# A change to a kernel

A Trainium2 kernel in raw Bass. Each change is traced through the code before it is run; then its result is given, and at the end why.

## The inputs

From the reference program:

~~~python
D_MODEL = 2048
BATCH = 1
SEQ = 256
DEPTH = 1
DEC_BATCH = 8
DEC_SEQ = 4
PAST_LEN = 256
PAGE_SIZE = 128
HEAD_DIM = 128
N_HEADS = D_MODEL // HEAD_DIM
H_A = N_HEADS // 2
H_M = N_HEADS - H_A
W_A = H_A * HEAD_DIM
W_M = H_M * HEAD_DIM
MIX_WIDTH = W_A + W_M
QK_M = 2 * W_M
N_IN = 3 * W_A + H_A + QK_M + 2 * W_M + 2 * H_M
D_FF = 128 * ((8 * D_MODEL // 3 + 127) // 128)
CONV_W = 4
MLSTM_CHUNK = 64
Q_BLOCK = 128
EPS = 1e-6
ATTN_SCALE = HEAD_DIM ** -0.5
kernel_name = 'fox_mlstm_parallel_heads_macaron_step'
~~~

The reference program's inputs, by name, type and shape:

~~~text
x_prompt: float32 [1, 256, 2048]
x_sample: float32 [8, 4, 2048]
cache_k: float32 [1, 20, 128, 8, 128]
cache_v: float32 [1, 20, 128, 8, 128]
cache_logf: float32 [1, 20, 128, 8]
state_conv: float32 [1, 8, 3, 2048]
state_C: float32 [1, 8, 8, 128, 128]
state_n: float32 [1, 8, 8, 128]
state_m: float32 [1, 8, 8]
page_table: int32 [8, 2]
g_ffn1: float32 [1, 2048]
w1_gate: float32 [1, 2048, 5504]
w1_up: float32 [1, 2048, 5504]
w1_down: float32 [1, 5504, 2048]
g_mix: float32 [1, 2048]
w_in: float32 [1, 2048, 7192]
b_fox_f: float32 [1, 8]
b_m_i: float32 [1, 8]
b_m_f: float32 [1, 8]
conv_w: float32 [1, 4, 2048]
conv_b: float32 [1, 2048]
g_q: float32 [1, 128]
g_k: float32 [1, 128]
g_out_a: float32 [1, 8, 128]
g_out_m: float32 [1, 8, 128]
w_out: float32 [1, 2048, 2048]
g_ffn2: float32 [1, 2048]
w2_gate: float32 [1, 2048, 5504]
w2_up: float32 [1, 2048, 5504]
w2_down: float32 [1, 5504, 2048]
~~~

## The kernel

This version passes the check below. Parts that the changes do not touch are left out, as marked.

~~~python
from contextlib import ExitStack
import concourse.bass as bass
from concourse import mybir
from concourse.alu_op_type import AluOpType as ALU
F32 = mybir.dt.float32
F32R = mybir.dt.float32r
I32 = mybir.dt.int32
ACT = mybir.ActivationFunctionType
AX = mybir.AxisListType
P = 128
D = 2048
KD = D // P
TP = 256
NB = 8
TS = 4
SM = NB * TS
T = TP + SM
H = 8
HD = 128
# ... lines 20 to 36 left out
EXTS = CW - 1 + TS
# ... lines 38 to 62 left out
def build(nc, A, O):
# ... lines 64 to 66 left out
    def sem(name):
        if name not in sems:
            sems[name] = ctx.enter_context(nc.semaphore(name))
        return sems[name]
# ... lines 71 to 115 left out
    ps = ctx.enter_context(nc.psum_tensor("ps", [P, NBANK, 512], F32))
# ... lines 117 to 162 left out
    with scope_mixer:
        ya = m_("ya", [P, H, T])
        n0_rows, m0 = m_("n0_rows", [NB * H, HD]), m_("m0", [H, NB])
# ... lines 166 to 198 left out
        with scope:
# ... lines 200 to 212 left out
            r_row = l_("r_row", [H, T])
            (b_all, b_all_r), (R_all, R_all_r) = (twin("left", l_, n, [P, T]) for n in ("b_row", "R_row"))
            b_row, R_row = b_all[0:H, :], R_all[0:H, :]
            nR_parts = ym_root_parts = R_all_r, b_all_r
            nR_row, m_row = l_("nR_row", [H, T]), l_("m_row", [H, T])
            s_rows = l_("s_rows", [H, 3, SM])
# ... lines 219 to 225 left out
            n0T = l_("n0T", [P, NB * H])
# ... lines 227 to 234 left out
    bank_done, banks_free = sem("bank_done"), sem("banks_free")
# ... lines 236 to 274 left out
    def _(sp):
# ... lines 276 to 370 left out
        def values(p):
            pid = sp.value_load(pages_sb[0:1, p:p + 1], min_val=0, max_val=A["cache_v"].shape[1] - 1)
            sp.dma_start(v_page[p], A["cache_v"][0][bass.ds(pid, 1), :, :, :].rearrange("a s h d -> (a s) (h d)")
                         ).then_inc(v_loaded(p)[0], 16)
# ... lines 375 to 381 left out
        def load_pages():
# ... lines 383 to 385 left out
            for s in range(SLOTS):
                sp.wait_ge(w_hi_ready, groups["in_m"].turn * SLOTS + (s + 1))
                sp.wait_ge(w_lo_ready, groups["in_m"].turn * SLOTS + (s + 1))
                values(3 + s)
# ... lines 390 to 392 left out
            for p in range(3):
                values(p)
            for p in range(7, 10):
                sp.wait_ge(sem("sT_done"), (12, 13, 16)[p - 7])
                values(p)
            sp.wait_ge(sem("new_keys"), 1)
            for p in range(10, NB * NPG):
                if p == 14:
                    sp.wait_ge(sem("o_done"), H)
                values(p)
# ... lines 403 to 434 left out
    def _(pool):
# ... lines 436 to 443 left out
        nc.gpsimd.affine_select(out=block4[:, :].rearrange("p (b t) -> p b t", t=TS),
                                in_=ones[0:SM, 0:SM].rearrange("p (b t) -> p b t", t=TS), compare_op=ALU.is_ge,
                                fill=0.0, base=0, pattern=[[-TS, NB], [0, TS]], channel_multiplier=1)
# ... lines 447 to 449 left out
        nc.gpsimd.affine_select(out=block4[:, :].rearrange("p (b t) -> p b t", t=TS),
                                in_=block4[:, :].rearrange("p (b t) -> p b t", t=TS), compare_op=ALU.is_ge,
                                fill=0.0, base=TS - 1, pattern=[[TS, NB], [0, TS]],
# ... lines 453 to 473 left out
        for c, name in enumerate(("b_fox_f", "b_m_f", "b_m_i")):
            small(b_gates[:, c * H:(c + 1) * H], A[name].to_broadcast([P, H]))
        small(pages_sb[:, :], A["page_table"].rearrange("b n -> (b n)").unsqueeze(0))
# ... lines 477 to 508 left out
        for q in range(4):
            pool.dma_start(conv0_rows[q * SM:q * SM + 3 * NB, :].rearrange("r (c p) -> r c p", c=4),
                           A["state_conv"][0].rearrange("b r (c q p) -> (b r) c q p", q=4, p=P)[:, :, q, :]).then_inc(
                               sem("state_loaded"), 16)
        pool.dma_start(n0_rows[:, :], A["state_n"][0].rearrange("b h d -> (b h) d")).then_inc(sem("state_loaded"), 16)
        pool.dma_start(m0[:, :], A["state_m"][0].rearrange("b h -> h b")).then_inc(sem("state_loaded"), 16)
# ... lines 515 to 545 left out
        store(O["m_prompt"][0].rearrange("b h -> h b"), m_row[:, TP - 1:TP])
        store(O["m_sample"][0].rearrange("b h -> h b"),
              m_row[:, TP:T].rearrange("h (b t) -> h b t", t=TS)[:, :, TS - 1])
# ... lines 549 to 565 left out
    def _(act):
# ... lines 567 to 784 left out
        nc.scalar.activation(em_row[:, :], m_row[:, :], ACT.Exp, scale=-1.0).then_inc(sem("rows_exp"), 1)
        nc.scalar.activation(ws_row[:, 0:TP], r_row[:, 0:TP], ACT.Exp, bias=nR_row[:, TP - 1:TP]).then_inc(sem("rows_exp"), 1)
        nc.scalar.activation(ws_row[:, TP:T], ws_row[:, TP:T], ACT.Exp).then_inc(sem("rows_exp"), 1)
        nc.scalar.activation(s_rows[:, 0, :], s_rows[:, 0, :], ACT.Exp).then_inc(sem("rows_exp"), 1)
        sqrt(3, xt[0:H, 0, :], sq[0:H, 1, :])
        def conv_silu(j):
# ... lines 791 to 794 left out
            nc.scalar.activation(ext[:, j, TP:T].rearrange("p (b t) -> p b t", t=TS),
                                 conv_acc[:, j % 2, EXT:EXTW].rearrange("p (b t) -> p b t", t=EXTS)[:, :, 0:TS],
# ... lines 797 to 909 left out
    def _(dve):
        chain = [0]
        def link(ins):
            chain[0] += 1
            ins.then_inc(sem("dve_chain"), 1)
            dve.wait_ge(sem("dve_chain"), chain[0])
        def split_lo(turn, slot, width):
            dve.wait_ge(w_hi_ready, turn * SLOTS + (slot + 1))
            nc.vector.tensor_tensor(w_lo[:, slot, 0:width], w_raw[:, slot, 0:width], w_hi[:, slot, 0:width].bitcast(F32),
                                    ALU.subtract).then_inc(w_lo_ready, 1)
# ... lines 920 to 953 left out
        def parts(x, hi, lo):
            link(nc.vector.tensor_copy(hi, x))
            return nc.vector.tensor_tensor(lo, x, hi.bitcast(F32), ALU.subtract)
# ... lines 957 to 963 left out
        def ya_operand_lo(h):
            dve.wait_ge(sem("xn_hi"), 32 + h + 1)
            nc.vector.tensor_tensor(ya_lo[:, h, :], ya[:, h, :], ya_hi[:, h, :].bitcast(F32),
                                    ALU.subtract).then_inc(sem("xn_ready"), 1)
# ... lines 968 to 971 left out
        def ym_operand_lo(h):
            dve.wait_ge(sem("xn_hi"), 32 + H + h + 1)
            nc.vector.tensor_tensor(ym_lo[:, h, :], vm[:, h, :], ym_hi[:, h, :].bitcast(F32),
                                    ALU.subtract).then_inc(sem("xn_ready"), 1)
# ... lines 976 to 985 left out
        def x_lo(i, t):
# ... lines 987 to 990 left out
            nc.vector.scalar_tensor_tensor(lo[:, t, :], src, vecs[:, gain:gain + 1], hi[:, t, :].bitcast(F32),
                                           ALU.mult, ALU.subtract).then_inc(sem("xn_ready"), 1)
# ... lines 993 to 1049 left out
        def small_vectors():
# ... lines 1051 to 1054 left out
            nc.vector.tensor_tensor(seq_rows[:, :].rearrange("p (g j t) -> p g j t", g=2, j=4),
                                    ps[:, 6, 192:224].rearrange("p (g j t) -> p g j t", g=2, j=4),
                                    strip[:, :].unsqueeze(1).unsqueeze(3).to_broadcast([P, 2, 4, TS]), ALU.mult)
        def vectors_scaled():
            nc.vector.tensor_scalar(gq_scaled[:, :], vecs[:, V_GQ:V_GQ + 1], SCALE, None, ALU.mult)
            nc.vector.tensor_tensor(w_gates, w_gates, vecs[:, V_MIX:V_MIX + KD].unsqueeze(2).to_broadcast([P, KD, 3 * H]),
# ... lines 1061 to 1077 left out
        def swiglu(n):
            hid_hi, hid_lo = mem[n]["hid"]
            gate, up = mem[n]["gate"], mem[n]["up"]
            for part in "cab":
# ... lines 1082 to 1094 left out
                def hidden(i):
# ... lines 1096 to 1104 left out
                    for j in range(nj):
                        dve.wait_ge(sem("hid_hi_ready"), i * 4 + (t0 + j + 1))
                        nc.vector.tensor_tensor(hid_lo[:, i * 4 + (f0 + j), :], up[:, j, :],
                                                hid_hi[:, i * 4 + (f0 + j), :].bitcast(F32),
                                                ALU.subtract).then_inc(sem("hid_ready"), 1)
# ... lines 1110 to 1177 left out
        nc.vector.tensor_copy(spread[:, :].rearrange("p (j s) -> p j s", j=4),
                              ident[0:SM, 0:SM].unsqueeze(1).to_broadcast([SM, 4, SM]))
# ... lines 1180 to 1182 left out
        nc.vector.tensor_copy(sel[:, :, :], ident[:, 0:H].unsqueeze(2).to_broadcast([P, H, P])).then_inc(banks_free, NBANK)
# ... lines 1184 to 1210 left out
        def gates_biased():
            dve.wait_ge(sem("gates_done"), 2)
            nc.vector.tensor_tensor(G[:, 0:2, :], ps[:, 7, 0:48].rearrange("p (t g) -> p t g", t=2),
                                    b_gates[:, :].unsqueeze(1).to_broadcast([P, 2, 3 * H]), ALU.add)
# ... lines 1215 to 1229 left out
        def head_roots():
# ... lines 1231 to 1241 left out
            for a in range(2):
                ins = nc.vector.scalar_tensor_tensor(lo[:, a, :], root, q_or_k[:, a:a + 1], hi[:, a, :].bitcast(F32),
                                                     ALU.mult, ALU.subtract)
# ... lines 1245 to 1269 left out
        nc.vector.tensor_tensor(sel_apart[:, :, :].rearrange("p (r g) n -> p r g n", r=2),
                                rows[:, 0:2, :].unsqueeze(3).to_broadcast([P, 2, 4, P]),
                                rows[:, 2:4, :].unsqueeze(3).to_broadcast([P, 2, 4, P]), ALU.add)
        for x in neg_c_parts:
            ins = nc.vector.tensor_scalar(x[:, :], ones[:, 0:1].to_broadcast([P, TP]), 0.0, None, ALU.mult)
        link(ins)
        split_pair(g.turn + g.turns, 2, g.width)
        for i in range(1, 4):
            turn0 = g.turn + i * g.turns
            for kt in range(g.turns):
                if kt >= 1 and (i, kt) != (3, 1):
                    split_pair(turn0 + kt, 2, g.width)
                if i == 1 and kt == 1:
                    gates_to_rows()
                if i == 1 and kt == 3:
                    log1p_end()
                if i == 3 and kt == 2:
                    k_norm(6)
                    k_norm(7)
                    for h in range(4):
                        q_norm(h)
                if i == 3 and kt == 3:
                    for h in range(4, H):
                        q_norm(h)
                    c_out()
                split_pair(turn0 + kt + 1, 0, g.width if (i, kt) != (3, g.turns - 1) else UW)
                if i == 1 and kt == 1:
                    gates_biased()
                if i == 1 and kt == 2:
                    log1p_begin()
                if i == 3 and kt == 0:
                    head_roots()
                if i == 3 and kt == 1:
                    nc.vector.memset(rs[:, :, :], 0.0)
                    for h in range(6):
                        k_norm(h)
            in_a_out(i)
            split_pair(turn0 + g.turns, 2, g.width if i < 3 else UW)
        def s_mask(h):
            dve.wait_ge(sem("s_done"), h + 1)
            b = h % 2
            if h >= 2:
                dve.wait_ge(sem("pt_done"), h - 1)
            for q, c0, c1 in ((0, 0, P), (1, P, 384)):
                link(nc.vector.tensor_tensor(Sm[:, b, c0:c1], ps[:, b, c0:c1], mask_q[:, c0:c1], ALU.add))
                link(nc.vector.tensor_reduce(mx[:, b, q:q + 1], Sm[:, b, c0:c1], AX.X, ALU.max))
            nc.vector.tensor_scalar(nmx[:, b, :], mx[:, b, :], -1.0, None, ALU.mult).then_inc(sem("s_masked"), 1)
        def p_norm(h):
            b = h % 2
            dve.wait_ge(sem("p_exp"), 2 * (h + 1))
            link(nc.vector.reciprocal(rden[:, b, :], den[:, b, :]))
            nc.vector.tensor_scalar(Sm[:, b, 0:P], Sm[:, b, 0:P], rden[:, b, 0:1], None, ALU.mult)
            nc.vector.tensor_scalar(Sm[:, b, P:384], Sm[:, b, P:384], rden[:, b, 1:2], None,
                                    ALU.mult).then_inc(sem("p_ready"), 1)
        def o_copy(h):
            dve.wait_ge(sem("o_done"), h + 1)
            nc.vector.tensor_copy(ya[:, h, 0:TP], ps[:, 4, 0:TP]).then_inc(sem("ya_ready"), 1)
        def queries_apart(b):
            if b >= 2:
                dve.wait_ge(sem("sT_done"), NPG * (b - 1))
            nc.vector.tensor_tensor(
                qz[:, b % 2, :].rearrange("p (h g q) -> p h g q", h=H, g=NB),
                qa[:, :, TP:T].rearrange("p h (g q) -> p h g q", g=NB),
                one_hot[:, b, 0:NB].unsqueeze(1).unsqueeze(3).to_broadcast([P, H, NB, TS]), ALU.mult).then_inc(sem("qz_ready"), 1)
        nc.vector.tensor_scalar(nl_new[:, :].rearrange("p (h s) -> p h s", h=H),
                                LF[0:SM, 2, 0:H].unsqueeze(2).to_broadcast([SM, H, SM]), -1.0, None, ALU.mult)
        dve.wait_ge(sem("lf_past_loaded"), 16 * NB * NPG)
        for c in range(NPG):
            last = nc.vector.tensor_scalar(
                nl_past[:, c, :].rearrange("p (h b q) -> p h b q", b=NB, h=H),
                lf_past[:, :, :].rearrange("p (b c) h -> p h b c", c=NPG)[:, :, :, c].unsqueeze(3)
                .to_broadcast([P, H, NB, TS]), -1.0, None, ALU.mult)
        last.then_inc(sem("nl_ready"), 1)
        dve.wait_ge(sem("qk_normed"), 2 * H)
        queries_apart(0)
        s_mask(0)
        s_mask(1)
        for h in range(H):
            p_norm(h)
            if h + 1 < NB:
                queries_apart(h + 1)
            if h >= 2:
# ... lines 1352 to 1363 stand in the diff
        nc.vector.reciprocal(rden[:, 0, :], rden[:, 0, :])
        r_s, R_s = (x[:, TP:T].rearrange("h (b t) -> h b t", t=TS) for x in (r_row, R_row))
        dve.wait_ge(sem("rows_done"), 2)
        link(nc.vector.memset(b_all[:, :], 0.0))
        nc.vector.tensor_copy(R_all_r[:, :], b_all[:, :])
        link(nc.vector.tensor_copy(b_all_r[:, :], b_all[:, :]))
        nc.vector.tensor_copy(b_row[:, :], ps[0:H, 4, 0:T])
        dve.wait_ge(sem("sample_pT_ready"), 2)
        for p in range(NB * NPG):
            b, c = p // NPG, p % NPG
            if p >= 4:
                dve.wait_ge(sem("sample_pv"), p - 3)
            nc.vector.tensor_tensor(
                pz[:, p % 4, :].rearrange("p (h b q) -> p h b q", h=H, b=NB),
                PTs[:, c * 256:(c + 1) * 256].rearrange("p (h b q) -> p h b q", h=H, b=NB),
# ... lines 1379 to 1394 stand in the diff
            ins = nc.vector.tensor_scalar(out_rows[:, g2 * HD:(g2 + 1) * HD], ps[:, 2, g2 * HD:(g2 + 1) * HD],
                                          rden[:, 0, g2:g2 + 1], None, ALU.mult)
        ins.then_inc(sem("out_rows_ready"), 1)
        dve.wait_ge(out_stored, 6 * 16)
        nc.vector.memset(ext[:, :, 0:CW - 1], 0.0).then_inc(sem("ext_edges"), 1)
        nc.vector.tensor_copy(
            ext[:, :, EXT:EXTW].rearrange("p j (b r) -> p j b r", r=EXTS)[:, :, :, 0:CW - 1],
            ps[:, 7, :].rearrange("p (j r) -> p j r", j=2 * H)[:, :, 0:3 * NB].rearrange("p j (b r) -> p j b r", b=NB)
            ).then_inc(sem("ext_edges"), 1)
# ... lines 1404 to 1409 stand in the diff
        dve.wait_ge(sem("ya_summed"), 1)
        nc.vector.tensor_scalar(sq[0:H, 1, :], ps[0:H, 5, 0:T], 1.0 / HD, EPS, ALU.mult, ALU.add).then_inc(sem("mean_ready"), 1)
        dve.wait_ge(sem("mean_ready"), 3 + 1)
        nc.vector.memset(vmn[:, 0:2, :, HD:HD + 1], 1.0).then_inc(banks_free, 3)
        dve.wait_ge(sem("rows_exp"), 4)
        nc.vector.tensor_copy(s_rows[:, 1, :], nR_row[:, TP:T])
        ins = nc.vector.tensor_copy(s_rows[:, 2, :], ws_row[:, TP:T])
        ins.then_inc(sem("s_rows_ready"), 1)
        parts(nR_row[:, :], *(x[0:H, :] for x in nR_parts))
        def ya_roots():
            y, tmp, v = xt[0:H, 0, :], xt[0:H, 1, :], sq[0:H, 1, :]
            nc.vector.tensor_scalar(rs_r[:, :, :], ones[:, 0:1].unsqueeze(2).to_broadcast([P, 2, T]), 0.0, None, ALU.mult)
            dve.wait_ge(sem("sqrt_ready"), 3 + 1)
            link(nc.vector.reciprocal(y, y))
            link(nc.vector.tensor_tensor(tmp, y, y, ALU.mult))
            link(nc.vector.scalar_tensor_tensor(tmp, v, -0.5, tmp, ALU.mult, ALU.mult))
            link(nc.vector.scalar_tensor_tensor(y, tmp, 1.5, y, ALU.add, ALU.mult))
            parts(y, *(x[0:H, :] for x in ya_root_parts))
            nc.vector.tensor_tensor(sq[0:H, 0, 0:H * SM].rearrange("p (h s) -> p h s", h=H),
                                    y[:, TP:T].unsqueeze(1).to_broadcast([H, H, SM]),
                                    ident[0:H, 0:H].unsqueeze(2).to_broadcast([H, H, SM]),
                                    ALU.mult).then_inc(sem("root_ready"), 1)
            nc.vector.tensor_tensor(ya[:, :, TP:T], ya[:, :, TP:T],
                                    vecs[:, V_GA:V_GA + H].unsqueeze(2).to_broadcast([P, H, SM]), ALU.mult)
        def conv(j):
            if j >= 2:
                dve.wait_ge(sem("conv_used"), 2 * (j - 1))
            n = EXTW - CW + 1
            for c in range(CW):
                w, src, acc = vecs[:, V_CW + c * 16 + j:V_CW + c * 16 + j + 1], ext[:, j, c:c + n], conv_acc[:, j % 2, 0:n]
                if c == 0:
                    link(nc.vector.tensor_scalar(acc, src, w, None, ALU.mult))
                elif c < CW - 1:
                    link(nc.vector.scalar_tensor_tensor(acc, src, w, acc, ALU.mult, ALU.add))
                else:
                    nc.vector.scalar_tensor_tensor(acc, src, w, acc, ALU.mult, ALU.add).then_inc(sem("conv_done"), 1)
        g = groups["in_m"]
        for i in range(3):
            width = UW if i < 2 else IN_O.width
            if i == 0:
                split_turns(g, g.turn, g.turns, UW)
            else:
                for t in range(g.turns):
                    for j in conv_first((i - 1) * g.turns + t):
                        conv(j)
                    split_pair(g.turn + i * g.turns + (t + 1), 0, UW if t < g.turns - 1 else width)
                    conv(conv_second((i - 1) * g.turns + t))
                    if t < g.turns - 1:
                        split_pair(g.turn + i * g.turns + (t + 1), 2, UW)
            for b in range(NBANK):
                wait_bank(dve, g, g.turn + i * g.turns, g.index + i, b)
                if i < 2:
                    j = i * H + b
                    nc.vector.tensor_tensor(ext[:, j, CW - 1:EXT], ps[:, b, 0:TP], rsx[:, 0:TP], ALU.mult)
                    nc.vector.tensor_tensor(
                        ext[:, j, EXT:EXTW].rearrange("p (b r) -> p b r", r=EXTS)[:, :, CW - 1:EXTS],
                        ps[:, b, TP:T].rearrange("p (b t) -> p b t", t=TS),
                        rsx[:, TP:T].rearrange("p (b t) -> p b t", t=TS), ALU.mult).then_inc(banks_free, 1)
                else:
                    nc.vector.tensor_tensor(vm[:, b, :], ps[:, b, 0:T], rsx[:, :], ALU.mult).then_inc(banks_free, 1)
            split_pair(g.turn + (i + 1) * g.turns, 2, width)
            if i < 2:
                dve.wait_ge(banks_free, NBANK + (g.index + i + 1) * NBANK)
                x = ext[:, i * H:(i + 1) * H, :]
                nc.vector.tensor_copy(conv_last[:, i * H:(i + 1) * H, 0:3], x[:, :, EXT - 3:EXT]).then_inc(sem("conv_last"), 1)
                nc.vector.tensor_copy(conv_last[:, i * H:(i + 1) * H, 3:27].rearrange("p j (b r) -> p j b r", r=3),
                                      x[:, :, EXT:EXTW].rearrange("p j (b r) -> p j b r", r=EXTS)[:, :, :, TS:EXTS]
                                      ).then_inc(sem("conv_last"), 1)
            if i == 0:
                ya_roots()
        seq = lambda x, i: x[:, :, 16 * i:16 * (i + 1)].rearrange("p h (j t) -> p h j t", j=4)
        by_seq = lambda x, i: x.rearrange("p h (j q) -> p h j q", j=4)[:, :, :, TS * i:TS * (i + 1)]
        halves = [slice(16 * i, 16 * (i + 1)) for i in range(2)]
        def split_o(step):
            split_pair(IN_O.turn + step // 2, step % 2 * 2, IN_O.width if step < 16 else OUT_A.width)
        def in_o_out(i):
            for b in range(4):
                wait_bank(dve, IN_O, IN_O.turn + i * IN_O.turns, IN_O.index + i, b)
                nc.vector.tensor_tensor(om[:, 4 * i + b, :], ps[:, b, 0:T], rsx[:, :],
                                        ALU.mult).then_inc(banks_free, 1 if b < 3 else 5)
        def k_weighted(i):
            t, half = i // 2, i % 2
            dve.wait_ge(sem("kT_done"), 6 + i + 1)
            nc.vector.tensor_tensor(
                kmn[:, t, half * 512:(half + 1) * 512].rearrange("p (h d) -> p h d", h=4),
                ps[:, (6, 7, 4, 6)[i], :].rearrange("p (h d) -> p h d", h=4),
                nat[:, 3 + t, 4 * half:4 * half + 4].unsqueeze(2).to_broadcast([P, 4, HD]), ALU.mult).then_inc(sem("kw_ready"), 1)
        def v_apart(i):
            dve.wait_ge(sem("vsT_done"), i + 1)
            nc.vector.tensor_tensor(
                v_seq[:, 4 * i:4 * i + 4, :, :],
                ps[:, 4 + i, :].rearrange("p (h e) -> p h e", h=4).unsqueeze(2).to_broadcast([P, 4, 2, HD]),
                seq_half[:, :].unsqueeze(1).unsqueeze(3).to_broadcast([P, 4, 2, HD]), ALU.mult).then_inc(sem("v_seq_ready"), 1)
        for step in range(16):
# ... lines 1504 to 1517 left out
            if step == 4:
                dve.wait_ge(sem("nat_done"), 1)
                nc.vector.tensor_copy(nat[:, :, :], ps[:, 6, 0:48].rearrange("p (a h) -> p a h", h=H)).then_inc(sem("nat_ready"), 1)
                link(nc.vector.tensor_tensor(Ws, s_all[0:SM, :, 1, :], mask4_t[:, :].unsqueeze(1).to_broadcast([SM, H, SM]), ALU.add))
                dve.wait_ge(sem("nat_ready"), 1)
                nc.vector.tensor_tensor(Ws, Ws, nat[0:SM, 2, :].unsqueeze(2).to_broadcast([SM, H, SM]),
# ... lines 1524 to 1550 left out
            if step == 10:
                w_last = s_all[:, :, 0, :].rearrange("p h (b t) -> p h b t", t=TS)[:, :, :, TS - 1]
                n_out = n_new[:, 1:1 + NB, :].rearrange("p b h -> p h b")
                link(nc.vector.tensor_tensor(n_out, w_last, n0T[:, :].rearrange("p (b h) -> p h b", h=H), ALU.mult))
# ... lines 1555 to 1578 left out
        for i in range(2):
            ins = nc.vector.tensor_tensor(
                qn[:, :, halves[i]].rearrange("p h (b t) -> p h b t", t=TS),
                qw[i][:, :, halves[i]].rearrange("p h (b t) -> p h b t", t=TS),
                n0T[:, 32 * i:32 * (i + 1)].rearrange("p (b h) -> p h b", h=H).unsqueeze(3).to_broadcast([P, H, 4, TS]),
                ALU.mult)
        ins.then_inc(sem("qn_ready"), 1)
        for h in range(H):
            dve.wait_ge(sem("dC_done"), 2 * h + 1)
            for b in (1, 2, 3, 5, 6, 7, 0, 4):
                if b == 0:
                    dve.wait_ge(sem("dC_done"), 2 * h + 2)
                x, c = C_ring[h % 4][:, b, :], TS * b + TS - 1
# ... lines 1592 to 1625 left out
        link(nc.vector.tensor_tensor(r_row[:, :], ws_row[:, :], ws_row[:, :], ALU.mult))
        for c, den_h, sum_h in pieces:
            ins = nc.vector.tensor_tensor(xt[0:H, 0, c], sum_h, r_row[:, c], ALU.mult)
# ... lines 1629 to 1716 left out
    def _(pe):
# ... lines 1718 to 1763 left out
        def first_group(i, g, x_hi, x_lo, x_ready):
# ... lines 1765 to 1770 left out
            if i == 0:
# ... lines 1772 to 1775 left out
                mm(ps[:, 6, 160:162], spread[:, :], block4[:, 0:2 * TS:TS], start=True, stop=True)
# ... lines 1777 to 1894 left out
            for kt in range(g.turns):
                turn_products(g, g.turn + i * g.turns, g.index + i, kt, xm_hi, xm_lo, kt == 0, kt == g.turns - 1, xr, beside)
        def natural(src, bank0, made, read=None):
            for i in range(6):
                (t, n), half = TT[i // 2], i % 2
                if read:
                    pe.wait_ge(sem(read), i + 1)
                for j in range(4):
                    ins = tr(ps[0:n, bank0 + i, j * P:(j + 1) * P], src(4 * half + j, t * P, n), ident[:, :])
                ins.then_inc(sem(made), 1)
        add = dict(start=False, stop=True, skip_group_check=True)
        def scores(h):
            if h >= 2:
                pe.wait_ge(sem("s_masked"), h - 1)
            blocks = [(q, ps[:, h % 2, c0:c1], c1 - c0) for q, c0, c1 in ((0, 0, P), (1, P, 384))]
            for q, out, n in blocks:
                mm(out, qa[:, h, q * P:(q + 1) * P], ka[:, h, 0:n], start=q == 0, stop=False, skip_group_check=True)
            for q, out, n in blocks:
                for x in neg_c_parts:
                    ins = mm(out, sel[:, h, :], x[:, 0:n], start=False, stop=x is neg_c_parts[1], skip_group_check=True)
            ins.then_inc(sem("s_done"), 1)
        def new_keys():
            for h in range(H):
                r = h % 4 * SM
                ins = mm(ps[r:r + SM, 1, 384 + h // 4 * SM:384 + (h // 4 + 1) * SM], qa[:, h, TP:T], ka[:, h, TP:T],
                         start=h < 4, stop=True, skip_group_check=True)
            ins.then_inc(sem("new_keys"), 1)
            pe.wait_ge(sem("nl_ready"), 1)
            for g2 in range(2):
                r = slice(g2 * P, (g2 + 1) * P)
                o2 = ps[:, 1, 384 + g2 * SM:384 + (g2 + 1) * SM]
                mm(o2, nl_past[:, 0, r], ones[:, 0:SM], **add)
                mm(o2, nl_past[:, 1, r], ones[:, 0:SM], **add)
                mm(o2, nl_new[:, r], upper4[:, :], **add)
                mm(o2, spread[:, :], mask4_q[:, :], **add)
        def page_decays():
            for g2 in range(2):
                r = slice(g2 * P, (g2 + 1) * P)
                o0, o1 = ps[:, 6, g2 * 256:g2 * 256 + P], ps[:, 6, g2 * 256 + P:(g2 + 1) * 256]
                mm(o0, nl_past[:, 0, r], upper[:, :], start=g2 == 0, stop=True, skip_group_check=True)
                mm(o1, nl_past[:, 0, r], ones[:, :], **add)
                mm(o1, nl_past[:, 1, r], upper[:, :], **add)
        def probs_t(h):
            pe.wait_ge(sem("p_ready"), h + 1)
            if h >= 2:
                pe.wait_ge(sem("pt_ready"), h - 1)
            for c in range(3):
                ins = tr(ps[:, 2 + h % 2, c * P:(c + 1) * P], Sm[:, h % 2, c * P:(c + 1) * P], ident[:, :])
            ins.then_inc(sem("pt_done"), 1)
        def values(h):
            pe.wait_ge(sem("pt_ready"), h + 1)
            if h >= 1:
                pe.wait_ge(sem("ya_ready"), h)
            mm(ps[:, 4, 0:TP], vn[:, 0, h * HD:(h + 1) * HD], PT[:, h % 2, 0:TP], start=True, stop=True)
            mm(ps[:, 4, P:TP], vn[:, 1, h * HD:(h + 1) * HD], PT[:, h % 2, TP:384], start=False, stop=True,
               skip_group_check=True).then_inc(sem("o_done"), 1)
        def page_scores(p):
            b, c = p // NPG, p % NPG
            pe.wait_ge(sem(f"page_loaded{p % KRING}"), 16 * (p // KRING + 1))
            pe.wait_ge(sem("qz_ready"), b + 1)
            for h in range(H):
                r, col = h % 4 * SM, h // 4 * 256 + c * P
                ins = mm(ps[r:r + SM, 6, col:col + P], qz[:, b % 2, h * SM:(h + 1) * SM],
                         key_page[p % KRING][:, h * P:(h + 1) * P], **add)
            ins.then_inc(sem("sT_done"), 1)
        pe.wait_ge(banks_free, G_M * NBANK + 1)
        pe.wait_ge(sem("neg_c_ready"), 1)
        scores(0)
        pe.wait_ge(sem("in_a_read"), 1)
        natural(lambda h, c, n: ya[:, h, c:c + n], 2, "vT_done")
        new_keys()
        scores(1)
        pe.wait_ge(sem("vn_ready"), 5)
        pe.wait_ge(sem("kn_ready"), 6)
        page_decays()
        pe.wait_ge(sem("vn_ready"), 6)
        for h in range(H):
            if h + 2 < H:
                scores(h + 2)
            probs_t(h)
# ... lines 1975 to 1982 stand in the diff
        def ya_sum(j):
            pe.wait_ge(sem("sq_ready"), SUM_Y + j + 1)
            mm(ps[0:H, 5, 0:TP], one_hot[:, j, 0:H], sq_ring[(SUM_Y + j) % 4][:, 0:TP], start=j == 0, stop=True,
               skip_group_check=True).then_inc(sem("sum_done"), 1)
        gi_ = lambda t, n=P: G[0:n, t, 2 * H:3 * H]
        for bank, up, one, up4 in ((3, neg_upper, neg_ones, neg_upper4), (4, upper, ones, upper4)):
            for t in range(2):
                o = ps[0:H, bank, t * P:(t + 1) * P]
                if bank == 3:
                    mm(o, gi_(t), ident[:, :], start=True, stop=False)
                if t == 1:
                    mm(o, lf(0, 1), one[:, :], start=bank == 4, stop=False)
                mm(o, lf(t, 1), up[:, :], start=bank == 4 and t == 0, stop=True)
            o = ps[0:H, bank, TP:T]
            if bank == 3:
                mm(o, gi_(2, SM), ident[0:SM, 0:SM], start=True, stop=False)
            mm(o, lf(2, 1, SM), up4[:, :], start=bank == 4, stop=True).then_inc(sem("rows_done"), 1)
        for c in range(4):
            ins = tr(ps[:, 7, c * P:(c + 1) * P], conv0_rows[:, c * P:(c + 1) * P], ident[:, :])
        ins.then_inc(sem("edges_done"), 1)
        for g2 in range(2):
            pe.wait_ge(sem("sample_exp"), 2 * (g2 + 1))
            tr(ps[:, 0, g2 * P:(g2 + 1) * P], Ps[:, g2, 0:P], ident[:, :])
            tr(ps[:, 0, 256 + g2 * P:256 + (g2 + 1) * P], Ps[:, g2, P:2 * P], ident[:, :])
            ins = tr(ps[0:SM, 2, 256 + g2 * P:256 + (g2 + 1) * P], Ps[:, g2, 2 * P:T], ident[:, :])
        ins.then_inc(sem("sample_pT"), 1)
        for j in range(4):
            ya_sum(j)
        pe.wait_ge(sem("sample_pT_ready"), 2)
        for h in range(H):
            r = h % 4 * SM
            mm(ps[r:r + SM, 2, h // 4 * HD:(h // 4 + 1) * HD], PTn[:, h * SM:(h + 1) * SM],
               vn[0:SM, 2, h * HD:(h + 1) * HD], start=h < 4, stop=True, skip_group_check=True)
        for p in range(NB * NPG):
            pe.wait_ge(*v_loaded(p))
            pe.wait_ge(sem("pz_ready"), p + 1)
            for h in range(H):
                r = h % 4 * SM
                ins = mm(ps[r:r + SM, 2, h // 4 * HD:(h // 4 + 1) * HD], pz[:, p % 4, h * SM:(h + 1) * SM],
                         v_page[p][:, h * HD:(h + 1) * HD], **add)
            ins.then_inc(sem("sample_pv"), 1)
            if 2 <= p < 6:
                ya_sum(p + 2)
        pe.wait_ge(sem("out_rows_ready"), 1)
        for g2 in range(2):
            ins = tr(ps[:, 6, g2 * P:(g2 + 1) * P], out_rows[:, g2 * HD:(g2 + 1) * HD], ident[:, :])
        ins.then_inc(sem("sample_pT"), 1)
        pe.wait_ge(sem("ext_edges"), 2)
        g, xr = groups["in_m"], (sem("xn_ready"), 16)
        def ya_sample_sums(step, b):
            if step == 0 and b == 2:
                pe.wait_ge(sem("ya_sample_sq"), 1)
                for h in range(H):
                    ins = mm(ps[0:H, 5, TP:T], one_hot[:, h, 0:H], sq_ring[0][:, h * SM:(h + 1) * SM], **add)
                ins.then_inc(sem("ya_summed"), 1)
        for kt in range(g.turns):
            turn_products(g, g.turn, g.index, kt, xm_hi, xm_lo, kt == 0, kt == g.turns - 1, xr, ya_sample_sums)
        with pe.Fori(1, 3) as i:
            group_products(g, i, xm_hi, xm_lo, xr)
        def s_spread(i):
            pe.wait_ge(banks_free, NBANK + IN_O.index * NBANK)
            pe.wait_ge(sem("s_rows_ready"), 1)
            for j in range(4):
                ins = mm(ps[:, 6 + i, j * 96:(j + 1) * 96], sel[0:H, 4 * i + j, :].bitcast(F32), s_rows[:, :, :],
                         start=True, stop=True)
            ins.then_inc(sem("s_all_done"), 1)
        def v_natural(i, bank):
            (t, n), half = TT[i // 2], i % 2
            for j in range(4):
                ins = tr(ps[0:n, bank, j * P:(j + 1) * P], vm[:, 4 * half + j, t * P:t * P + n], ident[:, :])
            ins.then_inc(sem("vT_done"), 1)
        def rows_natural():
            for a, row in enumerate((r_row, ws_row)):
                for t, n in TT:
                    ins = tr(ps[0:n, 6, (3 * a + t) * H:(3 * a + t + 1) * H], row[:, t * P:t * P + n], ident[0:H, 0:H])
            ins.then_inc(sem("nat_done"), 1)
        def k_natural(i, bank):
            for j in range(4):
                ins = tr(ps[:, bank, j * P:(j + 1) * P], ext[:, H + 4 * (i % 2) + j, i // 2 * P:(i // 2 + 1) * P], ident[:, :])
            ins.then_inc(sem("kT_done"), 1)
# ... lines 2063 to 2143 left out
        add = dict(start=False, skip_group_check=True)
# ... lines 2145 to 2267 left out
_OUTS = [("y_prompt", (1, TP, D)), ("y_sample", (NB, TS, D)), ("k_prompt", (1, 1, TP, H, HD)),
         ("v_prompt", (1, 1, TP, H, HD)), ("logf_prompt", (1, 1, TP, H)), ("conv_prompt", (1, 1, CW - 1, QK)),
         ("C_prompt", (1, 1, H, HD, HD)), ("n_prompt", (1, 1, H, HD)), ("m_prompt", (1, 1, H)),
         ("k_sample", (1, NB, TS, H, HD)), ("v_sample", (1, NB, TS, H, HD)), ("logf_sample", (1, NB, TS, H)),
# ... lines 2272 to 2288 left out
~~~

## The check

Each version is built for the chip and then run in the instruction-level simulator with its race detector on. The run must end, and the outputs must be finite and agree with the reference within bounds. A version can fail by a data race, a semaphore race, a deadlock, NaN or inf, wrong values, a read of memory that it has not written, or a refusal by the build. The simulator fills memory that was never written with NaN and refuses most reads of bytes that still belong to an earlier tile. The race detector takes semaphore waits and drains, with what follows from them, as order. Queue order serves between TensorE's matmuls and transposes, except in the row-tile case below; on another engine it does not order a compute instruction's write after an earlier compute instruction's read, whatever the distance. It also counts as data races, when nothing orders them, two engines on one PSUM bank and 32-partition quadrant, reads included; two matmuls from different row tiles of one tiling mode into one bank and quadrant; and two Pool instructions in which different Q7 cores both read or both write the same 16 partitions, the cores being counted from each operand's start partition. A wait on an engine's compute instruction covers its earlier compute instructions. Most reads of SBUF or PSUM bytes last written under another tensor's name are refused, padding included.

## Change 1, to the kernel above

~~~diff
--- before.py
+++ after.py
@@ -1352,12 +1352,12 @@
                 o_copy(h - 2)
             if h + 2 < H:
                 s_mask(h + 2)
+        o_copy(H - 2)
         dve.wait_ge(sem("sT_done"), NB * NPG)
         nc.vector.tensor_reduce(mx[:, 0, :], ps[:, 6, :].rearrange("p (g s) -> p g s", g=2), AX.X, ALU.max)
         link(nc.vector.tensor_reduce(mx[:, 1, :], ps[:, 1, 384:448].rearrange("p (g s) -> p g s", g=2), AX.X, ALU.max))
         link(nc.vector.tensor_tensor(mx[:, 0, :], mx[:, 0, :], mx[:, 1, :], ALU.max))
         nc.vector.tensor_scalar(nmx[:, 0, :], mx[:, 0, :], -1.0, None, ALU.mult).then_inc(sem("sample_max"), 1)
-        o_copy(H - 2)
         o_copy(H - 1)
         dve.wait_ge(sem("sample_exp"), 4)
         link(nc.vector.tensor_tensor(rden[:, 0, :], den[:, 0, :], den[:, 1, :], ALU.add))
@@ -1379,16 +1379,6 @@
                 one_hot[:, b, 0:NB].unsqueeze(1).unsqueeze(3).to_broadcast([P, H, NB, TS]), ALU.mult).then_inc(sem("pz_ready"), 1)
             if p == 12:
                 link(nc.vector.tensor_copy(r_row[:, :], ps[0:H, 3, 0:T]))
-            if p == 13:
-                nc.vector.tensor_tensor_scan(R_row[:, 0:TP], r_row[:, 0:TP], r_row[:, 0:TP], 0.0, ALU.max, ALU.max)
-        dve.wait_ge(sem("state_loaded"), 6 * 16)
-        for t in range(TS):
-            link(nc.vector.tensor_tensor(R_s[:, :, t], r_s[:, :, t], m0[:, :] if t == 0 else R_s[:, :, t - 1], ALU.max))
-        nc.vector.tensor_tensor(m_row[:, :], b_row[:, :], R_row[:, :], ALU.add)
-        link(nc.vector.tensor_scalar(nR_row[:, :], R_row[:, :], -1.0, None, ALU.mult))
-        nc.vector.tensor_tensor(s_rows[:, 0, :].rearrange("h (b t) -> h b t", t=TS),
-                                m0[:, :].unsqueeze(2).to_broadcast([H, NB, TS]), R_s, ALU.subtract)
-        nc.vector.tensor_copy(n0T[:, :], ps[:, 4, T:T + NB * H])
         dve.wait_ge(sem("edges_done"), 1)
         dve.wait_ge(sem("sample_pv"), NB * NPG)
         for g2 in range(2):
@@ -1404,6 +1394,15 @@
         dve.wait_ge(sem("sample_pT"), 2)
         nc.vector.tensor_copy(ya[:, :, TP:T], ps[:, 6, 0:256].rearrange("p (h s) -> p h s", h=H)).then_inc(
             sem("ya_ready"), 1)
+        dve.wait_ge(sem("state_loaded"), 6 * 16)
+        nc.vector.tensor_tensor_scan(R_row[:, 0:TP], r_row[:, 0:TP], r_row[:, 0:TP], 0.0, ALU.max, ALU.max)
+        for t in range(TS):
+            link(nc.vector.tensor_tensor(R_s[:, :, t], r_s[:, :, t], m0[:, :] if t == 0 else R_s[:, :, t - 1], ALU.max))
+        nc.vector.tensor_tensor(m_row[:, :], b_row[:, :], R_row[:, :], ALU.add)
+        link(nc.vector.tensor_scalar(nR_row[:, :], R_row[:, :], -1.0, None, ALU.mult))
+        nc.vector.tensor_tensor(s_rows[:, 0, :].rearrange("h (b t) -> h b t", t=TS),
+                                m0[:, :].unsqueeze(2).to_broadcast([H, NB, TS]), R_s, ALU.subtract)
+        nc.vector.tensor_copy(n0T[:, :], ps[:, 4, T:T + NB * H])
         nc.vector.tensor_tensor(ws_row[:, TP:T].rearrange("h (b t) -> h b t", t=TS), r_s,
                                 R_s[:, :, TS - 1].unsqueeze(2).to_broadcast([H, NB, TS]),
                                 ALU.subtract).then_inc(sem("rows_sum"), 4)
@@ -1975,8 +1974,9 @@
             if h >= 1:
                 values(h - 1)
             page_scores(2 * h)
+            if h == H - 1:
+                values(H - 1)
             page_scores(2 * h + 1)
-        values(H - 1)
         pe.wait_ge(sem("state_loaded"), 6 * 16)
         pe.wait_ge(sem("ya_ready"), H)
         tr(ps[:, 4, T:T + NB * H], n0_rows[:, :], ident[0:NB * H, 0:NB * H])
~~~

### Trace

1. Hunks in diff order.
 - DVE: `o_copy(H - 2)` moves ahead of the `sT_done` wait; it reads bank 4, writes `ya[:, 6, 0:TP]` and increments `ya_ready`.
 - DVE: the scan at `p == 13` and the block after the `pz` loop are removed. They touch `R_row`, `m_row`, `nR_row`, `s_rows`, `n0T`, bank 4 columns 288:352 and the `state_loaded` wait.
 - DVE: the same block, scan first, is placed after the `ya` sample copy and before `ws_row`, so after both `ext_edges` increments.
 - PE: `values(H - 1)` moves ahead of `page_scores(15)`; it uses bank 4, `PT`, `pt_ready`, `ya_ready` and `o_done`.

2. Does the earlier `values(7)` wait on something behind it? At h = 7, PE runs `probs_t(7)`, `values(6)`, `page_scores(14)`, `values(7)`, `page_scores(15)`. `values(6)` needs `ya_ready` 6, and `o_copy(5)` at DVE trip h = 7 gives the sixth. `values(7)` needs `ya_ready` 7, from `o_copy(6)`, which needs only `o_done` 7. DVE now issues that copy before waiting for `sT_done` 16, so this loop is open. The wait for `pt_ready` 8 depends on `probs_t(7)`, already issued; its producer's lines are left out, and no printed line makes it depend on `sT_done` 16.

3. Is bank 4 safe across that move? `values(7)` follows `o_copy(6)` through `ya_ready` 7, and `o_copy(7)` follows `o_done` 8. The n0 transpose waits for `ya_ready` 8. On SP, `values(14)` waits for `o_done` 8, now reached sooner. `mx[:, 0, :]` was last read in `s_mask(6)`, and the later `link` waits cover that read.

4. Is the moved arithmetic ordered? `r_row` is copied under a `link` at p = 12. The scan precedes four linked `R_s` steps, the first reading `m0` after `state_loaded` 96. Waiting on those links covers the scan before `m_row` reads `R_row`. `link` on `nR_row` covers `m_row`. `ws_row` then reads `r_s` and linked `R_s`. Its increment `rows_sum` by 4 comes after the whole block, so that signal still covers it. `b_row` was written long before and is covered too. The store waits for `m_row` are left out.

5. Who writes what `n0T` reads? PE does `tr(ps[:, 4, T:T + NB * H], ...)` before the row products; the DVE wait `rows_done` 2 covers it. Columns 288:352 stay inside the 512 of bank 4. The producer side holds.

6. Which PE write comes next to bank 4? After `sample_pT`, PE executes `pe.wait_ge(sem("ext_edges"), 2)` and then `turn_products` for `in_m`, whose eight outputs include bank 4. Previously the `n0T` copy stood before both `ext_edges` increments on DVE, so that wait covered the read. Now the DVE order is `ext_edges` 1, `ext_edges` 2, `sample_pT` 2, the `ya` copy, scan, five links, and only then the read of bank 4.

7. Does another wait restore the order? `ya_sample_sums` at step 0, b = 2 waits for `ya_sample_sq` 1. The squares need the `ya` sample copy, signalled by `ya_ready`, but that copy is itself ahead of the moved block. It therefore says nothing about the `n0T` read.

8. Does `banks_free` restore it? The next visible DVE increment is 3, on the `vmn` memset, after `ya_summed` and `mean_ready` 4. The three banks still in use then are 5 (sums), 6 (`out_rows` transposes) and 7 (conv edges). `ya_summed` is issued by PE during its b = 2 visit, and an eight-bank group leaves five earlier credits, for banks 0 to 4. The increments for those five and the wait inside `turn_products` are left out, but no printed increment stands between the moved `n0T` copy and `ya_summed`. Bank 4 can thus be written while the copy is pending.

9. How does the check see this? The Trainium skill's "PSUM — Partial Sum Buffer" states that a TensorE write and a VectorE read on one bank and quadrant collide whatever the columns. Product columns 0:288 need not overlap 288:352. Both accesses span all four quadrants, and nothing visible orders PE's write after the read.

10. Weighing: the move of `values(7)` closes with `o_copy(6)`, and the row chain closes with its links. The bank 4 read displaced past `ext_edges` is left unordered with the `in_m` products. The forecast is a data race on PSUM bank 4, with the hidden bank credits as the remaining doubt.

Verdict before the run: it fails with a data race (chance of passing: 14 in 100).

### Result

The version failed with a data race.

~~~text
PsumBankConflict: PSUM bank conflict (core 0): PE WRITE(ps) and the earlier DVE READ(ps) both use PSUM bank 4, partitions 0-31, and nothing orders them: the earlier instruction is DVE instruction #908 and engine PE is only synchronized with DVE instructions through #899.
Prior Instruction I-6019 : DVE TensorCopy out=[dt.float32@n0T_set:[[64, 128], [1, 64]]] in=[dt.float32@ps_set+2336:[[4096, 128], [1, 64]]] 
Current Instruction I-11612 :  PE Matmult wait:S[banks_free]>=157 out=[dt.float32@ps_set+2048:[[4096, 128], [1, 288]]] in=[dt.float32r@xm_hi_set:[[4608, 128], [1, 288]], dt.float32r@w_hi_set+512:[[4096, 128], [1, 128]]] start_tensor_calc=True stop_tensor_calc=False tile_size=(128, 128) tile_position=(0, 0) 
~~~

## Trying a fix

Steps 6 and 7 found it. DVE #908 is the `n0T` copy (+2336 is bank 4, column 288); counting back, #899 is the `ya` copy. The matmult writes 288 columns from +2048. The copy must again stand before both `ext_edges` increments; the row arithmetic can stay moved.

~~~diff
--- before.py
+++ after.py
@@ -1380,4 +1380,5 @@
             if p == 12:
                 link(nc.vector.tensor_copy(r_row[:, :], ps[0:H, 3, 0:T]))
+        nc.vector.tensor_copy(n0T[:, :], ps[:, 4, T:T + NB * H])
         dve.wait_ge(sem("edges_done"), 1)
         dve.wait_ge(sem("sample_pv"), NB * NPG)
@@ -1403,5 +1404,4 @@
         nc.vector.tensor_tensor(s_rows[:, 0, :].rearrange("h (b t) -> h b t", t=TS),
                                 m0[:, :].unsqueeze(2).to_broadcast([H, NB, TS]), R_s, ALU.subtract)
-        nc.vector.tensor_copy(n0T[:, :], ps[:, 4, T:T + NB * H])
         nc.vector.tensor_tensor(ws_row[:, TP:T].rearrange("h (b t) -> h b t", t=TS), r_s,
                                 R_s[:, :, TS - 1].unsqueeze(2).to_broadcast([H, NB, TS]),
~~~

PE waits for `ext_edges` 2 before the `in_m` products, and that wait again covers the bank 4 read. The transpose that feeds `n0T` is ordered by `rows_done` 2, already awaited on DVE. The moved scan and row steps read only SBUF and keep their links and `rows_sum`. No count changes. What remains is a left-out reader of `m_row` or `nR_row` that relied on an earlier DVE signal, which seems unlikely. Chance of passing: 88 in 100.

The patched version passed the check.

The run shows that the `n0T` copy before both `ext_edges` increments is enough, and that the moved row arithmetic passes where change 1 put it; the patched version was not run on a chip. The try's "must again stand before both" is stricter than the rule: PE waits for `ext_edges` 2, so a place before the second increment would also be covered. The patch cures the fault and gives up only the late place of that copy. Taking #899 for the `ya` copy assumes that waits are not numbered, which the message does not show. No other line that was moved later reads or writes PSUM, so none of them needs mending for a bank conflict; `o_copy(H - 2)` also reads bank 4, but it was moved earlier.

## Why change 1 failed

The Trainium skill's "PSUM — Partial Sum Buffer" decides the case: two engines on one bank and quadrant collide whatever the columns. Before the change, the copy preceded both `ext_edges` increments on DVE, so PE's wait for 2 covered it. On a chip, nothing in the failing version orders the two. If they overlap, the skill gives `PSUM_COLLISION`, with colliding reads returning wrong data, here `n0T`.

The trace in hindsight. The forecast was right. Step 6 decided it, and step 9 applied the bank and quadrant rule to disjoint columns. Step 8 rested on left-out credit increments and the hidden wait in `turn_products`; the message settles that doubt, since even with its `banks_free` wait PE is not synchronized with the copy. Step 2 assumed that the left-out producer of `pt_ready` was independent of `sT_done`; the patched version keeps the moved `values(H - 1)` and `o_copy(H - 2)`, so that move passes the check.

To carry over. When a PSUM read moves later on its engine, find the semaphore increment by which the next writer of that bank on another engine was held back and check that the read still precedes it, or another increment that orders that write after the read, even if the columns are disjoint.
